# A change to a kernel

A Trainium2 kernel in Tile. Each change is traced through the code before it is run; then its result is given, and at the end why.

## The inputs

From the reference program:

~~~python
D_MODEL = 1024
BATCH = 1
SEQ = 2048
DEPTH = 1
HEAD_A = 64
N_HEADS_A = 8
C_A = N_HEADS_A * HEAD_A
R_DECAY = 64
R_ICLR = 64
R_VRES = 32
GN_EPS = HEAD_A * 1e-5
C_B = 512
CONV_W = 3
C_C = 512
POOL_WINDOWS = (2, 4, 8, 16)
N_POOL_GROUPS = 4
G_C = C_C // N_POOL_GROUPS
N_BRANCH = 3
BRANCH_W = 512
NORM_EPS = 1e-6
N_RWKV_IN = 4 * C_A + R_DECAY + R_ICLR
N_CONV_IN = 4 * C_B
N_POOL_IN = 2 * C_C
N_GATE_IN = N_BRANCH * D_MODEL
N_IN = N_RWKV_IN + N_CONV_IN + N_POOL_IN + N_GATE_IN
kernel_name = 'hybrid_rwkv7_shortconv_pool_gated_parallel'
_drawn_inputs = setup_inputs
def setup_inputs(seed: int = 0) -> dict:
    key = jax.random.key(seed)
    ks = iter(jax.random.split(key, 32))
    nrm = lambda shape, scale: scale * jax.random.normal(next(ks), shape, jnp.float32)
    uni = lambda shape, lo, hi: jax.random.uniform(next(ks), shape, jnp.float32, lo, hi)
    L = DEPTH
    Lv = DEPTH - 1
    return {
        'x': nrm((BATCH, SEQ, D_MODEL), 1.0),
        'pre_norm_w': 1.0 + nrm((L, D_MODEL), 0.1),
        'post_norm_w': 1.0 + nrm((L, D_MODEL), 0.1),
        'w_in': nrm((L, D_MODEL, N_IN), D_MODEL ** -0.5),
        'mu_shift': uni((L, N_RWKV_IN), 0.0, 1.0),
        'rwkv_w0': uni((L, C_A), -6.0, -1.0),
        'rwkv_w_up': nrm((L, R_DECAY, C_A), 0.1 * R_DECAY ** -0.5),
        'rwkv_a0': nrm((L, C_A), 0.1),
        'rwkv_a_up': nrm((L, R_ICLR, C_A), R_ICLR ** -0.5),
        'rwkv_k_k': 0.85 + nrm((L, C_A), 0.05),
        'rwkv_k_a': 1.0 + nrm((L, C_A), 0.05),
        'rwkv_r_k': nrm((L, N_HEADS_A, HEAD_A), 0.1),
        'rwkv_gn_w': 1.0 + nrm((L, C_A), 0.1),
        'rwkv_gn_b': nrm((L, C_A), 0.02),
        'vres_down': nrm((Lv, D_MODEL, R_VRES), D_MODEL ** -0.5),
        'vres_mu': uni((Lv, R_VRES), 0.0, 1.0),
        'vres_v0': nrm((Lv, C_A), 0.1),
        'vres_up': nrm((Lv, R_VRES, C_A), R_VRES ** -0.5),
        'conv_w': nrm((L, CONV_W, C_B), CONV_W ** -0.5),
        'pool_w': nrm((L, N_POOL_GROUPS, G_C, G_C), G_C ** -0.5),
        'pool_scale': 1.0 + nrm((L, C_C), 0.1),
        'w_branch': nrm((L, N_BRANCH, BRANCH_W, D_MODEL), BRANCH_W ** -0.5),
        'w_out': nrm((L, D_MODEL, D_MODEL), D_MODEL ** -0.5),
    }
def setup_inputs(seed=0):
    import zlib
    import numpy as np
    out = dict(_drawn_inputs(seed))
    spreads = {}
    factors = {'rwkv_w_up': 33.002, 'rwkv_a0': 4.165, 'rwkv_k_k': 8.262, 'rwkv_gn_b': 7.843}
    for name, (base, spread) in spreads.items():
        noise = np.random.default_rng([zlib.crc32(name.encode()), seed]).standard_normal(out[name].shape)
        drawn = base * np.exp(spread * noise) if base else spread * noise
        out[name] = __import__('jax').numpy.asarray(drawn.astype(out[name].dtype))
    for name, factor in factors.items():
        out[name] = (out[name] * factor).astype(out[name].dtype)
    return out
~~~

## The kernel

This version passes the check below. Parts that the changes do not touch are left out, as marked.

~~~python
import math
from contextlib import ExitStack
import concourse.bass as bass
import concourse.tile as tile
from concourse import mybir
from concourse.masks import make_identity
from concourse._compat import with_exitstack
F32 = mybir.dt.float32
F32R = mybir.dt.float32r
BF16 = mybir.dt.bfloat16
AF = mybir.ActivationFunctionType
ALU = mybir.AluOpType
AX = mybir.AxisListType
PSUM = bass.MemoryType.PSUM
P = 128
D = 1024
T = 2048
TH = 1024
BLK = 512
HK = 4
OPS = ("B11", "B21", "T2", "T1", "T3", "B22", "T4")
NB = TH // BLK
KT = D // P
C_A = 512
NCT = 4
N_RWKV = 4 * C_A + 128
OFF_CONV = N_RWKV
OFF_POOL = OFF_CONV + 4 * 512
OFF_GATE = OFF_POOL + 2 * 512
GN_EPS = 64 * 1e-5
NORM_EPS = 1e-6
WINDOWS = (2, 4, 8, 16)
DECAY = math.exp(-0.5)
V_MU = 0
V_W0 = 17
V_A0 = 21
V_KK = 25
V_KA = 29
V_RK = 33
V_GNW = 37
V_GNB = 41
V_CONV = 45
V_PS = 57
V_N = 61
@with_exitstack
def trunk_kernel(ctx, tc, x, pre_norm_w, post_norm_w, w_in, mu_shift, rwkv_w0, rwkv_w_up,
# ... lines 47 to 49 left out
    pe, act, dve, pool, sp = nc.tensor, nc.scalar, nc.vector, nc.gpsimd, nc.sync
# ... lines 51 to 56 left out
    cst = ctx.enter_context(tc.tile_pool(name="cst", bufs=1))
    hp_ = ctx.enter_context(tc.tile_pool(name="hT", bufs=7))
    wp = ctx.enter_context(tc.tile_pool(name="wp", bufs=3))
    wk = ctx.enter_context(tc.tile_pool(name="wk", bufs=6))
    xp = ctx.enter_context(tc.tile_pool(name="xp", bufs=3))
    rp = ctx.enter_context(tc.tile_pool(name="rp", bufs=1))
    ps = ctx.enter_context(tc.tile_pool(name="ps", bufs=4, space=PSUM))
    rD = tc.dram_tile([P, NCT, T], F32, name="rD")
    kD = tc.dram_tile([P, NCT, T], F32, name="kD")
    vD = tc.dram_tile([P, NCT, T], F32, name="vD")
    zD = tc.dram_tile([P, NCT, T], F32, name="zD")
    twD = tc.dram_tile([P, T], F32, name="twD")
    yD = [tc.dram_tile([P, NCT, T], F32, name=f"yD{n}") for n in range(3)]
    pD = tc.dram_tile([P, NCT, T], F32, name="pD")
    gD = [tc.dram_tile([KT, P, T], F32, name=f"gD{n}") for n in range(3)]
    mD = tc.dram_tile([P, KT, T], F32, name="mD")
    hD = {o: tc.dram_tile([P, HK, BLK], F32, name=f"hD{o}") for o in OPS}
    wD = {o: tc.dram_tile([P, HK, BLK], F32, name=f"wD{o}") for o in OPS if o[0] == "T"}
    hR = {(0, 0): hD["B11"], (1, 0): hD["B21"], (1, 1): hD["B22"],
          (0, 1): tc.dram_tile([P, HK, BLK], F32, name="hDB12")}
    def mm_bank():
        return ps.tile([P, BLK], F32, tag="mm", name="mm")
    def rk_bank():
        return ps.tile([P, BLK], F32, tag="rk", name="rk")
    def work(name):
        return wk.tile([P, BLK + 16], F32, tag="wk", name=name)
    def bc(ap, axis, n):
        u = ap.unsqueeze(axis)
        shape = list(u.shape)
        shape[axis] = n
        return u.to_broadcast(shape)
    last_x, last_lo = [None], [None]
    def load_x(j, n):
        xt = rp.tile([P, D], F32, tag=("XA", "BK", "GB", "BKs")[n % 4], name="xt")
        last_x[0] = sp.dma_start(xt, xT[j * P:(j + 1) * P, :]).ins
        return xt
    ident = cst.tile([P, P], F32, name="ident")
    make_identity(nc, ident)
    mhalf = cst.tile([P, 8], F32, name="mhalf")
    pool.memset(mhalf, -0.5)
    x0 = [load_x(0, 0), load_x(4, 1)]
    prow = rp.tile([KT, P], F32, tag="sb", name="prow")
    sp.dma_start(prow, pre_norm_w[0].rearrange("(n p) -> n p", p=P))
    x0 += [load_x(1, 2), load_x(5, 3)]
    pvec = cst.tile([P, KT], F32, name="pvec")
    vec = cst.tile([P, V_N], F32, name="vec")
    def vcol(c):
        return vec[:, c:c + 1]
    def wsplit(src):
        hi = wp.tile([P, HK, P], F32R, tag="wh", name="wh")
        act.copy(hi, src)
        lo = wp.tile([P, HK, P], F32R, tag="wl", name="wl")
        pool.tensor_tensor(lo, src, hi.bitcast(F32), ALU.subtract)
        return hi, lo
    def raw_piece(src):
        w = wp.tile([P, HK, P], F32, tag="ws", name="ws", bufs=5)
        sp.dma_start(w, src)
        return w
    def w_block(w, q, c):
        return w[q * BLK:(q + 1) * BLK, c:c + P].rearrange("(k p) n -> p k n", p=P)
    def load_w(w, c):
        return [wsplit(raw_piece(w_block(w, q, c))) for q in range(w.shape[0] // BLK)]
    def in_pair(ops, c1, c2, sink):
        return pair(ops, [w_block(w_in, q, c) for c in (c1, c2) for q in range(2)], sink)
    def product(bank, wt, op, start, stop=True):
        (hi, lo), (th, tl) = wt, op
        for k in range(HK):
            pe.matmul(bank, hi[:, k, :], th[k], start=start and k == 0, stop=False, skip_group_check=True)
            pe.matmul(bank, hi[:, k, :], tl[k], start=False, stop=False, skip_group_check=True)
            pe.matmul(bank, lo[:, k, :], th[k], start=False, stop=stop and k == HK - 1, skip_group_check=True)
    sums = [pool]
    def pair(ops, blocks, sink):
        a11, a21, a22, a12 = [raw_piece(blocks[n]) for n in (0, 2, 3, 1)]
        ba, bb = mm_bank(), mm_bank()
        product(ba, wsplit(a11), ops["B11"], True)
        p1 = work("p1")
        act.copy(p1[:, 16:], ba)
        sums[0].tensor_tensor(a11, a11, a21, ALU.subtract)
        yield
        product(bb, wsplit(a12), ops["B21"], True)
        dve.tensor_tensor(p1[:, 16:], p1[:, 16:], bb, ALU.add)
        s = wp.tile([P, HK, P], F32, tag="s", name="s", bufs=1)
        sums[0].tensor_tensor(s, a22, a11, ALU.subtract)
        sink(0, 0, p1[:, 16:], p1)
        yield
        product(ba, wsplit(s), ops["T2"], False)
        u2 = work("u2")
        act.copy(u2[:, 16:], ba)
        sums[0].tensor_tensor(a21, a21, a22, ALU.add)
        yield
        product(bb, wsplit(a21), ops["T1"], True)
        p5 = work("p5")
        act.copy(p5[:, 16:], bb)
        sums[0].tensor_tensor(a12, a12, s, ALU.subtract)
        yield
        product(ba, wsplit(a11), ops["T3"], False)
        u3 = work("u3")
        act.copy(u3[:, 16:], ba)
        dve.tensor_tensor(u3[:, 16:], u3[:, 16:], p5[:, 16:], ALU.add)
        sink(1, 1, u3[:, 16:], u3)
        yield
        product(bb, wsplit(a12), ops["B22"], False)
        dve.tensor_tensor(u2[:, 16:], u2[:, 16:], bb, ALU.add)
        sink(0, 1, u2[:, 16:], u2)
        yield
        product(ba, wsplit(a22), ops["T4"], False)
        sink(1, 0, ba, None)
        yield
    def single(ops, c):
        a1, a2 = load_w(w_in, c)
        ba, bb = mm_bank(), mm_bank()
        product(ba, a1, ops["B11"], True)
        p1 = work("p1")
        act.copy(p1[:, 16:], ba)
        yield
        product(bb, a1, ops["T1"], True, False)
        yield
        product(bb, a2, ops["B22"], False)
        dve.tensor_tensor(p1[:, 16:], p1[:, 16:], bb, ALU.add)
        yield
        product(ba, a2, ops["B21"], False)
        yield
        return [ba, p1[:, 16:]]
# ... lines 180 to 195 left out
    def new_op(o):
        hi = hp_.tile([P, HK, BLK], F32R, tag="hh", name=f"h{o}")
        lo = hp_.tile([P, HK, BLK], F32R, tag="hl", name=f"l{o}")
        return [hi[:, k, :] for k in range(HK)], [lo[:, k, :] for k in range(HK)]
    def spare_op(o):
        hi = rp.tile([P, HK, BLK], F32R, tag="XA", name=f"h{o}")
        lo = [rp.tile([P, 2, BLK], F32R, tag=t, name=f"l{o}") for t in ("BK", "GB")]
        return [hi[:, k, :] for k in range(HK)], [lo[k // 2][:, k % 2, :] for k in range(HK)]
    def fill_op(op, k, t, eng):
        act.copy(op[0][k], t)
        eng.tensor_tensor(op[1][k], t, op[0][k].bitcast(F32), ALU.subtract)
    def normalise(xs):
        ss = xp.tile([P, 4], F32, tag="ss", name="ss")
        for q, xt in enumerate(xs):
            act.activation(rk_bank(), xt, AF.Square, accum_out=ss[:, q:q + 1])
        rstd(ss)
        for xt in xs:
            dve.tensor_scalar(xt, xt, ss[:, 3:4], None, ALU.mult)
    def transposed(xt, q, o):
        bank = rk_bank()
        for k in range(HK):
            pe.transpose(bank[:, k * P:(k + 1) * P], xt[:, k * P:(k + 1) * P], ident)
        dve.tensor_tensor(o.rearrange("p (k t) -> p k t", k=HK), bank.rearrange("p (k t) -> p k t", k=HK),
                          bc(pvec[:, q * HK:(q + 1) * HK], 2, P), ALU.mult)
    LO = [pool if c == "p" else dve for c in "pdpdppddddd"]
    def first_ops(x0):
        ops = {o: (hp_.tile([P, HK, BLK], F32R, tag="hh", name=f"h{o}"),
                   hp_.tile([P, HK, BLK], F32R, tag="hl", name=f"l{o}")) for o in OPS}
# ... lines 224 to 227 left out
        tiles = {}
        def fetch(j):
            for b in range(2):
                jj = j + 4 * b
                xt = xs[jj] if jj in xs else load_x(jj, 2 * j + b)
                tiles[j, b] = [xt[:, q * BLK:(q + 1) * BLK] for q in range(2)]
                normalise(tiles[j, b])
        fetch(0)
        for j in range(4):
            B = {}
# ... lines 238 to 245 left out
            def put(o, t, eng):
                hi, lo = ops[o]
                t3 = t.rearrange("p (k t) -> p k t", k=HK)
                act.copy(hi[:, :, c0], t3)
                ins = eng.tensor_tensor(lo[:, :, c0], t3, hi[:, :, c0].bitcast(F32), ALU.subtract).ins
                if eng is pool:
                    last_lo[0] = ins
# ... lines 253 to 283 left out
    def stage_sums(block, dst):
        for k in range(2 * HK):
            k, cs = k // 2, slice(k % 2 * 256, k % 2 * 256 + 256)
            B = {}
# ... lines 288 to 299 left out
        def __init__(self, order, load, ahead):
            self.order, self.load, self.ahead = list(order), load, ahead
        def __getitem__(self, o):
            while self.order and (o in self.order or self.ahead):
                if o not in self.order and len(self) - self.index(o) > self.ahead:
                    break
                n = self.order.pop(0)
                self[n] = self.load(n)
            return super().__getitem__(o)
        def index(self, o):
            return list(self).index(o)
    early = {}
    def prefetch_op(o, ks):
        for k in ks:
            t = early[o, k] = work("hB")[:, :BLK]
            sp.dma_start(t, hD[o][:, k, :])
    def load_op(o):
        op = new_op(o)
        for k in range(HK):
            if (o, k) not in early:
                prefetch_op(o, [k])
            fill_op(op, k, early[o, k], dve)
        return op
    def rstd(ss):
        pool.tensor_tensor(ss[:, 2:3], ss[:, 0:1], ss[:, 1:2], ALU.add)
        pool.tensor_scalar(ss[:, 2:3], ss[:, 2:3], 1.0 / D, NORM_EPS, ALU.mult, ALU.add)
        pool.tensor_tensor(ss[:, 3:4], ss[:, 2:3], mhalf[:, 0:1], ALU.pow)
    def rwkv_cols(half, c, b, val):
        t0 = half * TH + b * BLK
        pm = work("pm")
        dve.tensor_copy(pm[:, 0:1], shc[:, c:c + 1])
        act.activation(pm[:, 1:BLK + 1], val, AF.Copy, scale=vcol(V_MU + c))
        dve.tensor_copy(shc[:, c:c + 1], pm[:, BLK:BLK + 1])
        sh = pm[:, 0:BLK]
        dve.scalar_tensor_tensor(sh, val, omu[:, c:c + 1], sh, ALU.mult, ALU.add)
        kind, i = divmod(c, NCT)
        if kind == 4:
            act.activation(sh[0:64], sh[0:64], AF.Tanh)
            sp.dma_start(twD[:, t0:t0 + BLK], sh)
            return
        if kind == 3:
            sh = silu2(sh)
        sp.dma_start((rD, kD, vD, zD)[kind][:, i, t0:t0 + BLK], sh)
    def rwkv_pair(half, h, c):
        later = []
        def sink(e, b, val, _):
            if (e, b) == (1, 1):
                later.append(val)
                return
            rwkv_cols(half, c + e, b, val)
            if e == 1:
                rwkv_cols(half, c + 1, 1, later[0])
        yield from in_pair(h, c * P, (c + 1) * P, sink)
    def rwkv_single(half, h, c):
        for b, val in enumerate((yield from single(h, c * P))):
            rwkv_cols(half, c, b, val)
    def el(name):
        return rp.tile([P, 8, 65], F32, tag="e", name=name, bufs=9)
    def flat(t):
        return t.rearrange("p a b -> p (a b)")[:, :BLK]
    def it(t):
        return flat(t).rearrange("p (i t) -> p i t", i=NCT)
    def ct(t):
        return flat(t).rearrange("p (a t) -> p a t", t=64)
    def c4(ap):
        return ap.rearrange("p (i c) t -> p i c t", c=2)
    def half_of(h):
        return slice(h * 64, h * 64 + 64)
    def rwkv_group(g):
        t0 = g * P
        r, k, v = el("r"), el("k"), el("v")
        tw = rp.tile([P, P], F32, tag="twd", name="twd")
        sp.dma_start(tw, twD[:, t0:t0 + P])
        for t, d in ((k, kD), (v, vD), (r, rD)):
            sp.dma_start(it(t), d[:, :, t0:t0 + P])
        yield 1
        bw, ba = rk_bank(), rk_bank()
        for i in range(NCT):
            pe.matmul(bw[:, i * P:(i + 1) * P], lora[0:64, i * P:(i + 1) * P], tw[0:64, :], start=True, stop=True)
        for i in range(NCT):
            pe.matmul(ba[:, i * P:(i + 1) * P], lora[64:128, i * P:(i + 1) * P], tw[64:128, :], start=True, stop=True)
        sw, ta = el("sw"), el("ta")
        kk, sq = el("kk"), el("sq")
        dve.tensor_tensor(it(kk), it(k), bc(vec[:, V_KK:V_KK + 4], 2, P), ALU.mult)
        act.activation(flat(sq), flat(kk), AF.Square)
        for i in range(NCT):
            act.activation(it(sw)[:, i], bw[:, i * P:(i + 1) * P], AF.Tanh, bias=hw0[:, i:i + 1], scale=0.5)
        for i in range(NCT):
            act.activation(it(ta)[:, i], ba[:, i * P:(i + 1) * P], AF.Tanh, bias=ha0[:, i:i + 1], scale=0.5)
        yield 1
        bs = rk_bank()
        for a in range(2 * NCT):
            for h in range(2):
                hs = half_of(h)
                pe.matmul(bs[hs, a:a + 1], ct(sq)[hs, a], blockones[hs, h * 64:h * 64 + 1], start=True, stop=True)
        bv = rk_bank()
        bv4 = bv.rearrange("p (c i v) -> p c i v", c=2, i=NCT)
        for c in range(2):
            for i in range(NCT):
                for h in range(2):
                    pe.matmul(bv4[half_of(1 - h), c, i], c4(ct(v))[half_of(h), i, c], ident[half_of(h), half_of(h)],
                              start=True, stop=True)
        dve.tensor_scalar(flat(sw), flat(sw), 1.0, None, ALU.add)
        S = el("S")
        dve.tensor_tensor_scan(flat(S), smask, flat(sw), 0.0, ALU.mult, ALU.add)
        m = rp.tile([P, 3, 8], F32, tag="gst", name="gst")
        rs = m[:, 2]
        dve.tensor_scalar(rs, bs[:, :8], 1e-24, None, ALU.max)
        dve.reciprocal(rs, rs)
        EG, EN = el("EG"), el("EN")
        pool.memset(EG[:, :, 0:1], 1.0)
        act.activation(EG[:, :, 1:65], ct(S), AF.Exp, scale=-0.5 * DECAY)
        act.activation(ct(EN), ct(S), AF.Exp, scale=0.5 * DECAY)
        for c in range(2):
            for h in range(2):
                for kind in range(2):
                    act.copy(stk[c][kind][half_of(1 - h), h], bv4[half_of(1 - h), c])
        yield 1
        f = el("f")
        for i in range(NCT):
            dve.tensor_scalar(it(f)[:, i], it(ta)[:, i], hka[:, i:i + 1], hkb[:, i:i + 1], ALU.mult, ALU.add)
        dve.tensor_tensor(flat(f), flat(f), flat(k), ALU.mult)
        BK = rp.tile([P, 2 * NCT, P], F32, tag="BK", name="BK")
# ... lines 423 to 429 left out
        XA = rp.tile([P, 2, NCT, 2, P], F32, tag="XA", name="XA")
        for h in range(2):
            hs = half_of(h)
            dve.scalar_tensor_tensor(XA[hs, h, :, :, 0:64], c4(ct(kk))[hs], -1.0, c4(EG[:, :, 0:64])[hs],
                                     ALU.mult, ALU.mult)
            dve.tensor_tensor(XA[hs, h, :, :, 64:128], c4(ct(r))[hs], c4(EG[:, :, 1:65])[hs], ALU.mult)
        for i in range(NCT):
            dve.scalar_tensor_tensor(it(r)[:, i], it(r)[:, i], qrk[:, i:i + 1], it(f)[:, i], ALU.mult, ALU.mult)
        yield 3
        GB = rp.tile([P, NCT, 2, P], F32, tag="GB", name="GB")
        for c in range(2):
            for h in range(2):
                hs, os_ = half_of(h), half_of(1 - h)
                bg = rk_bank()
                for i in range(NCT):
                    pe.matmul(bg[:, i * P:(i + 1) * P], BK[hs, 2 * i + c, :],
                              XA[hs, h, i, c, :], start=True, stop=True)
                g3 = bg.rearrange("p (i t) -> p i t", i=NCT)
                dve.tensor_tensor(GB[hs, :, c, :], g3[hs], bc(gmask[hs, :], 1, NCT), ALU.mult)
                dve.tensor_tensor(XA[os_, h, :, c, :], g3[os_], bc(gmask[os_, :], 1, NCT), ALU.mult)
            yield 1
        gn = GB.rearrange("p i c t -> p (i c) t")[:, :, 0:64]
        dve.tensor_tensor(gn, gn, bc(rs, 2, 64), ALU.mult)
        nd = tc.dram_tile([4, 2 * NCT, 32, 32], F32, name=f"nd{g}")
        for q in range(4):
            b2 = q % 2
            sp.dma_start(nd[q].rearrange("a s t -> s a t"),
                         GB[q * 32:q * 32 + 32].rearrange("p i c t -> p (i c) t")[:, :, b2 * 32:b2 * 32 + 32])
        BKs = rp.tile([P, 2, 2 * NCT, 64], F32, tag="BKs", name="BKs")
        for h in range(2):
            bt = rk_bank()
            for a in range(2 * NCT):
                pe.transpose(bt[:, a * 64:a * 64 + 64], BK[half_of(h), a, :],
                             ident[half_of(h), half_of(h)])
            act.copy(BKs[:, h].rearrange("p a k -> p (a k)"), bt)
            yield 1
        bb = rk_bank()
        pe.matmul(bb, blockones, flat(r), start=True, stop=True)
        dve.tensor_tensor(flat(v), bb, flat(v), ALU.mult)
        ndf = nd.rearrange("q a s t -> (q a) s t")
        NBt = rp.tile([P, 16, 16], F32, tag="BK", name="NB")
# ... lines 471 to 476 left out
        Tt = rp.tile([P, 8, 16], F32, tag="sa", name="Tt")
        tmp = rp.tile([P, 8, 16], F32, tag="sb", name="Ttmp")
# ... lines 479 to 492 left out
        Td = rp.tile([P, 2 * NCT, 64], F32, tag="BK", name="Td")
# ... lines 494 to 500 left out
        X = rp.tile([P, 2 * NCT, 32], F32, tag="sb", name="X")
# ... lines 502 to 513 left out
        T1 = rp.tile([P, 2 * NCT, 32], F32, tag="sc", name="T1")
# ... lines 515 to 519 left out
        b1v = b1[:, :256].rearrange("p (a t) -> p a t", a=8)
        b2v = b1[:, 256:].rearrange("p (a t) -> p a t", a=8)
        M1 = rp.tile([P, 2 * NCT, 32], F32, tag="sb", name="M1")
        lowr = [(slice(h * 64, h * 64 + 32), slice(h * 64 + 32, h * 64 + 64)) for h in range(2)]
        for h, (s0, s1) in enumerate(lowr):
            for a in range(2 * NCT):
                pe.matmul(b1v[s1, a], GB[s0, a // 2, a % 2, 32:64], T1[s0, a], start=True, stop=True,
                          tile_position=(h * 64, h * 64 + 32))
            act.copy(M1[s1], b1v[s1])
        yield 1
        for h, (s0, s1) in enumerate(lowr):
            for a in range(2 * NCT):
                pe.matmul(b2v[s0, a], M1[s1, a], TT[s1, a, 32:64], start=True, stop=True,
                          tile_position=(h * 64 + 32, h * 64))
            act.copy(TT[s0, :, 32:64], b2v[s0])
        by = rk_bank()
        by4 = by.rearrange("p (c i v) -> p c i v", c=2, i=NCT)
        ec = c4(EG)[:, :, :, 64]
        for c in range(2):
            SV, UV = stk[c]
            SN = stk[1 - c][0]
            br = rk_bank()
            r3 = br[:, :256].rearrange("p (i v) -> p i v", i=NCT)
            u3 = br[:, 256:].rearrange("p (i v) -> p i v", i=NCT)
            for i in range(NCT):
                for h in range(2):
                    pe.matmul(r3[half_of(h), i], XA[:, h, i, c, 0:64], SV[:, h, i], start=True, stop=True)
            R = rp.tile([P, NCT, 64], F32, tag="sa", name="R")
            act.copy(R, r3)
            yield 1
            for i in range(NCT):
                for h in range(2):
                    hs = half_of(h)
                    pe.matmul(u3[hs, i], TT[hs, 2 * i + c], R[hs, i], start=True, stop=True)
            rc = rs.rearrange("p (i c) -> p i c", c=2)
            for h in range(2):
                hs = half_of(h)
                dve.tensor_tensor(UV[hs, h], u3[hs], bc(rc[hs, :, c], 2, 64), ALU.mult)
            yield 1
            bS = rk_bank()
            s3 = bS[:, :256].rearrange("p (i v) -> p i v", i=NCT)
# ... lines 561 to 563 left out
            tS = rp.tile([P, NCT, 64], F32, tag="sc", name="tS")
# ... lines 565 to 569 left out
            for i in range(NCT):
                for h in range(2):
                    pe.matmul(by4[half_of(h), c, i], XA[:, h, i, c, 64:128], SV[:, h, i], start=True, stop=False)
                for h in range(2):
                    hs = half_of(h)
                    pe.matmul(by4[hs, c, i], GB[hs, i, c, 64:128], UV[hs, h, i], start=False, stop=True)
        by3 = by.rearrange("p (a v) -> p a v", a=8)
        dve.tensor_reduce(m[:, 0], by3, AX.X, ALU.add)
        dve.tensor_scalar(m[:, 0], m[:, 0], -1.0 / 64, None, ALU.mult)
        d, q = el("d"), el("q")
        dve.tensor_tensor(ct(d), by3, bc(m[:, 0], 2, 64), ALU.add)
        act.activation(flat(q), flat(d), AF.Square)
        dve.tensor_reduce(m[:, 1], ct(q), AX.X, ALU.add)
        dve.tensor_scalar(m[:, 1], m[:, 1], 1.0 / 64, GN_EPS, ALU.mult, ALU.add)
        pool.tensor_tensor(m[:, 2], m[:, 1], mhalf, ALU.pow)
# ... lines 585 to 587 left out
        yield 4
        bt = rk_bank()
        d4 = flat(d).rearrange("p (c i v) -> p c i v", c=2, i=NCT)
        for c in range(2):
            for i in range(NCT):
                for h in range(2):
                    hs = half_of(h)
                    o = i * P + c * 64
                    pe.matmul(bt[hs, o:o + 64], d4[hs, c, i], ident[hs, hs], start=True, stop=True)
        for i in range(NCT):
            act.activation(it(y)[:, i], bt[:, i * P:(i + 1) * P], AF.Identity,
                           bias=qgb[:, i:i + 1], scale=qgw[:, i:i + 1])
        dve.tensor_tensor(flat(y), flat(y), flat(v), ALU.add)
        pool.tensor_tensor(flat(y), flat(y), flat(z), ALU.mult)
        sp.dma_start(yD[0][:, :, t0:t0 + P], it(y))
        yield 1
    def silu2(val):
        t = work("silu")[:, :BLK]
        act.activation(t, val, AF.Tanh, scale=0.5)
        dve.scalar_tensor_tensor(t, t, 1.0, val, ALU.add, ALU.mult)
        return t
    def conv_tile(half, h, i):
        def col(n):
            return OFF_CONV + n * 512 + i * P
        got, ys = {}, {}
        def conv(e, b, val, _):
            got[e, b] = val
            for b in range(NB):
# ... lines 616 to 627 left out
        done = []
        def gated(e, b, val, _):
            dve.tensor_tensor(ys[b], ys[b], silu2(val) if e else val, ALU.mult)
            done.append(b)
            if done.count(b) == 2:
                t0 = half * TH + b * BLK
                sp.dma_start(yD[1][:, i, t0:t0 + BLK], ys[b])
        yield from in_pair(h, col(0), col(3), gated)
    def pool_tile(half, h, i):
        w = WINDOWS[i]
        def sink(e, b, val, u):
            t0 = half * TH + b * BLK
            if e:
                sp.dma_start(yD[2][:, i, t0:t0 + BLK], silu2(val))
                return
            dve.tensor_copy(u[:, 0:16], plc[:, i, :])
            dve.tensor_copy(plc[:, i, :], u[:, BLK:])
            bufs = [work("win0"), work("win1")]
            step, cur, n = 1, u, 0
            while step < w:
                o = bufs[n % 2]
                x0 = 2 * step - 1
                dve.tensor_tensor(o[:, x0:], cur[:, x0:], cur[:, x0 - step:BLK + 16 - step], ALU.add)
                cur = o
                step *= 2
                n += 1
            pl = bufs[n % 2]
            o = 0
            if half == 0 and b == 0:
                cnt = xp.tile([P, 16], F32, tag="cnt", name="cnt", bufs=1)
                pool.memset(cnt, 1.0 / w)
                for t in range(w - 1):
                    pool.memset(cnt[:, t:t + 1], 1.0 / (t + 1))
                dve.tensor_tensor(pl[:, 0:16], cur[:, 16:32], cnt, ALU.mult)
                dve.tensor_tensor(pl[:, 0:16], pl[:, 0:16], u[:, 16:32], ALU.subtract)
                o = 16
            dve.scalar_tensor_tensor(pl[:, o:BLK], cur[:, 16 + o:], 1.0 / w, u[:, 16 + o:], ALU.mult, ALU.subtract)
            sp.dma_start(pD[:, i, t0:t0 + BLK], pl[:, :BLK])
        yield from in_pair(h, OFF_POOL + i * P, OFF_POOL + 512 + i * P, sink)
    def mix_pooled(half):
        for i in range(NCT):
            pw = work("pw")[:, :P]
            sp.dma_start(pw, pool_w[i])
            pwh = wp.tile([P, P], F32R, tag="pwh", name="pwh", bufs=1)
            act.copy(pwh, pw)
            pwl = wp.tile([P, P], F32R, tag="pwl", name="pwl", bufs=1)
            pool.tensor_tensor(pwl, pw, pwh.bitcast(F32), ALU.subtract)
            for b in range(NB):
# ... lines 676 to 679 left out
                ph = wk.tile([P, BLK + 16], F32R, tag="wk", name="ph")[:, :BLK]
# ... lines 681 to 693 left out
    def gate_pair(half, h, n, d):
        def sink(e, b, val, tile_):
            t = work("gate")[:, :BLK] if tile_ is None else val
            act.activation(t, val, AF.Tanh, scale=0.5)
            t0 = half * TH + b * BLK
            sp.dma_start(gD[n][d + e, :, t0:t0 + BLK], t)
        yield from in_pair(h, OFF_GATE + n * D + d * P, OFF_GATE + n * D + (d + 1) * P, sink)
    def load_y(half, n, b):
        op = spare_op("y") if half and (n, b) == (1, 1) else new_op(f"y{n}")
        for i in range(NCT):
            t0 = half * TH + b * BLK
            y = more("ya") if half else work("ya")[:, :BLK]
            sp.dma_start(y, yD[n][:, i, t0:t0 + BLK])
            fill_op(op, i, y, dve)
        return op
    def more(name):
        return flat(el(name))
# ... lines 711 to 731 left out
    def wo_block(q, b, k, cs):
        r0 = q * BLK + k * P
        return w_out[r0:r0 + P, b * BLK + cs.start:b * BLK + cs.stop]
    def load_wo(o):
        op = spare_op("w") if o == "T2" else new_op(o)
        for k in range(HK):
            t = more("wo")
            if o[0] == "T":
                sp.dma_start(t, wD[o][:, k, :])
            else:
                sp.dma_start(t, wo_block(int(o[1]) - 1, int(o[2]) - 1, k, slice(0, BLK)))
            fill_op(op, k, t, dve)
        return op
    def out_pair(ops, post, j):
        xs, vals = {}, {}
        ss = [xp.tile([P, 4], F32, tag="ss", name="so") for _ in range(2)]
        for e in range(2):
            for b in range(2):
                xs[e, b] = more("xr")
                sp.dma_start(xs[e, b], xT[(j + e) * P:(j + e + 1) * P, b * BLK:(b + 1) * BLK])
        def sink(e, b, val, _):
            vals[e, b] = val
            act.activation(rk_bank(), val, AF.Square, accum_out=ss[e][:, b:b + 1])
            if (e, 1 - b) not in vals:
                return
            rstd(ss[e])
            for b in range(2):
                es = slice(b * BLK, (b + 1) * BLK)
                val = vals[e, b]
                o = val if (e, b) != (1, 0) else work("o")[:, :BLK]
                dve.scalar_tensor_tensor(o, val, ss[e][:, 3:4], post[:, es], ALU.mult, ALU.mult)
                dve.tensor_tensor(xs[e, b], xs[e, b], o, ALU.add)
                sp.dma_start(outT[(j + e) * P:(j + e + 1) * P, es], xs[e, b])
        def m_block(q, e):
            return mD[:, q * HK:(q + 1) * HK, (j + e) * P:(j + e + 1) * P]
        yield from pair(ops, [m_block(q, e) for e in range(2) for q in range(2)], sink)
    class Side:
        def __init__(self, gen, rate):
            self.gen, self.rate = gen, rate
            self.credit = 0.0
            self.done = False
        def advance(self):
            self.credit += self.rate
            while self.credit >= 1 and not self.done:
                self.credit -= 1
                if next(self.gen, 0) == 0:
                    self.done = True
        def finish(self):
            for _ in self.gen:
                pass
            self.done = True
    def groups(gs):
        for g in gs:
            for n in rwkv_group(g):
                for _ in range(n):
                    yield
    def run(gen, *sides):
        for _ in gen:
            for side in sides:
                side.advance()
    def first_proj(half, h, *sides):
        for c in (4, 6, 0, 2, 8, 10, 12, 14):
            if c == 0:
                run(rwkv_single(half, h, 16), *sides)
            if half == 0 and c == 4:
                with tc.issue_after(last_x[0]), tc.issue_after(last_lo[0]):
                    run(rwkv_pair(half, h, c), *sides)
            else:
                run(rwkv_pair(half, h, c), *sides)
    ops = first_ops(x0)
    vrow = rp.tile([P, P], F32, tag="sa", name="vrow")
# ... lines 803 to 812 left out
    dvec = cst.tile([P, 61], F32, name="dvec")
    used = [0]
    def derived(c, n, s1, s2):
        t = dvec[:, used[0]:used[0] + n]
        used[0] += n
        dve.tensor_scalar(t, vec[:, c:c + n], s1, s2, ALU.mult, ALU.add)
        return t
    omu = derived(V_MU, 17, -1.0, 1.0)
    hw0 = derived(V_W0, 4, 0.5, 0.0)
    ha0 = derived(V_A0, 4, 0.5, 0.0)
# ... lines 823 to 829 left out
    blockones = cst.tile([P, P], F32, name="blockones")
    pool.memset(blockones, 0.0)
    pool.memset(blockones[0:64, 0:64], 1.0)
    pool.memset(blockones[64:128, 64:128], 1.0)
    lora = cst.tile([P, C_A], F32, name="lora")
    sp.dma_start(lora[0:64, :], rwkv_w_up[0])
    sp.dma_start(lora[64:128, :], rwkv_a_up[0])
    gmask = cst.tile([P, P], BF16, name="gmask")
    pool.memset(gmask, 1.0)
    for h in range(2):
        for part, base in ((0, -1), (1, 0)):
            sl = gmask[h * 64:h * 64 + 64, part * 64:part * 64 + 64]
            pool.affine_select(out=sl, in_=sl, pattern=[[1, 64]], compare_op=ALU.is_ge, fill=0.0,
                               base=base, channel_multiplier=-1)
    smask = cst.tile([P, BLK], BF16, name="smask")
    pool.memset(smask, 1.0)
    pool.memset(smask.rearrange("p (c t) -> p c t", t=64)[:, :, 0:1], 0.0)
    tinit = cst.tile([P, 8, 16], BF16, name="tinit")
# ... lines 848 to 852 left out
    LT = cst.tile([P, 2 * NCT, 32], F32, name="LT")
    pool.memset(LT, 0.0)
    shc = cst.tile([P, 17], F32, name="shc")
    pool.memset(shc, 0.0)
    cvc = cst.tile([P, NCT, 2], F32, name="cvc")
    pool.memset(cvc, 0.0)
    plc = cst.tile([P, NCT, 16], F32, name="plc")
    pool.memset(plc, 0.0)
    stk = [[cst.tile([P, 2, NCT, 64], F32, name=f"stk{c}{k}") for k in range(2)] for c in range(2)]
    pool.memset(stk[0][0], 0.0)
    TT = cst.tile([P, 2 * NCT, 64], F32, name="TT")
# ... lines 864 to 869 left out
    for half in range(2):
# ... lines 871 to 892 left out
    for half in range(2):
# ... lines 894 to 899 left out
    sums[0] = dve
    post = rp.tile([P, D], F32, tag="BKs", name="post")
# ... lines 902 to 904 left out
_INS = ["x", "pre_norm_w", "post_norm_w", "w_in", "mu_shift", "rwkv_w0", "rwkv_w_up", "rwkv_a0", "rwkv_a_up",
        "rwkv_k_k", "rwkv_k_a", "rwkv_r_k", "rwkv_gn_w", "rwkv_gn_b", "conv_w", "pool_w", "pool_scale",
        "w_branch", "w_out"]
def kernel(**inputs):
# ... lines 909 to 913 left out
    for name in _INS:
        a = _np.ascontiguousarray(inputs[name])
        arrays[f"in_{name}"] = a
        args.append(nc.dram_tensor(f"in_{name}", a.shape, mybir.dt.from_np(a.dtype), kind="ExternalInput").ap())
    args.append(nc.dram_tensor("out", (1, T, D), F32, kind="ExternalOutput").ap())
# ... lines 919 to 923 left out
~~~

## The check

Each version is built for the chip and then run in the instruction-level simulator with its race detector on. The run must end, and the outputs must be finite and agree with the reference within bounds. A version can fail by a data race, a semaphore race, a deadlock, NaN or inf, wrong values, a read of memory that it has not written, or a refusal by the build. The simulator fills memory that was never written with NaN and refuses most reads of bytes that still belong to an earlier tile. Tile gives a tile its slot at its first write; tiles of one tag take their slots in the order in which the code first writes them, while other ready work may be reordered; a deadlock over slots is found when the kernel is built.

## Change 1, to the kernel above

~~~diff
--- before.py
+++ after.py
@@ -65,7 +65,7 @@
     kD = tc.dram_tile([P, NCT, T], F32, name="kD")
     vD = tc.dram_tile([P, NCT, T], F32, name="vD")
     zD = tc.dram_tile([P, NCT, T], F32, name="zD")
-    twD = tc.dram_tile([P, T], F32, name="twD")
+    loraD = [tc.dram_tile([P, NCT, T], F32, name=f"lora{n}D") for n in range(2)]
     yD = [tc.dram_tile([P, NCT, T], F32, name=f"yD{n}") for n in range(3)]
     pD = tc.dram_tile([P, NCT, T], F32, name="pD")
     gD = [tc.dram_tile([KT, P, T], F32, name=f"gD{n}") for n in range(3)]
@@ -85,6 +85,8 @@
         shape = list(u.shape)
         shape[axis] = n
         return u.to_broadcast(shape)
+    def half_of(h):
+        return slice(h * 64, h * 64 + 64)
     last_x, last_lo = [None], [None]
     def load_x(j, n):
         xt = rp.tile([P, D], F32, tag=("XA", "BK", "GB", "BKs")[n % 4], name="xt")
@@ -124,7 +126,7 @@
             pe.matmul(bank, hi[:, k, :], th[k], start=start and k == 0, stop=False, skip_group_check=True)
             pe.matmul(bank, hi[:, k, :], tl[k], start=False, stop=False, skip_group_check=True)
             pe.matmul(bank, lo[:, k, :], th[k], start=False, stop=stop and k == HK - 1, skip_group_check=True)
-    sums = [pool]
+    sums = [pool, pool, pool, pool]
     def pair(ops, blocks, sink):
         a11, a21, a22, a12 = [raw_piece(blocks[n]) for n in (0, 2, 3, 1)]
         ba, bb = mm_bank(), mm_bank()
@@ -136,18 +138,18 @@
         product(bb, wsplit(a12), ops["B21"], True)
         dve.tensor_tensor(p1[:, 16:], p1[:, 16:], bb, ALU.add)
         s = wp.tile([P, HK, P], F32, tag="s", name="s", bufs=1)
-        sums[0].tensor_tensor(s, a22, a11, ALU.subtract)
+        sums[1].tensor_tensor(s, a22, a11, ALU.subtract)
         sink(0, 0, p1[:, 16:], p1)
         yield
         product(ba, wsplit(s), ops["T2"], False)
         u2 = work("u2")
         act.copy(u2[:, 16:], ba)
-        sums[0].tensor_tensor(a21, a21, a22, ALU.add)
+        sums[2].tensor_tensor(a21, a21, a22, ALU.add)
         yield
         product(bb, wsplit(a21), ops["T1"], True)
         p5 = work("p5")
         act.copy(p5[:, 16:], bb)
-        sums[0].tensor_tensor(a12, a12, s, ALU.subtract)
+        sums[3].tensor_tensor(a12, a12, s, ALU.subtract)
         yield
         product(ba, wsplit(a11), ops["T3"], False)
         u3 = work("u3")
@@ -335,8 +337,7 @@
         kind, i = divmod(c, NCT)
         if kind == 4:
             act.activation(sh[0:64], sh[0:64], AF.Tanh)
-            sp.dma_start(twD[:, t0:t0 + BLK], sh)
-            return
+            return sh
         if kind == 3:
             sh = silu2(sh)
         sp.dma_start((rD, kD, vD, zD)[kind][:, i, t0:t0 + BLK], sh)
@@ -351,10 +352,28 @@
                 rwkv_cols(half, c + 1, 1, later[0])
         yield from in_pair(h, c * P, (c + 1) * P, sink)
     def rwkv_single(half, h, c):
+        up = wp.tile([P, HK, P], F32, tag="ws", name="up", bufs=5)
+        for n, w in enumerate((rwkv_w_up, rwkv_a_up)):
+            sp.dma_start(up[half_of(n)], w[0].rearrange("k (i n) -> k i n", i=NCT))
+        uh, ul = wsplit(up)
         for b, val in enumerate((yield from single(h, c * P))):
-            rwkv_cols(half, c, b, val)
+            t0 = half * TH + b * BLK
+            sh = rwkv_cols(half, c, b, val)
+            th, tl = [wk.tile([P, BLK + 16], F32R, tag="wk", name="tw")[:, :BLK] for _ in range(2)]
+            act.copy(th, sh)
+            dve.tensor_tensor(tl, sh, th.bitcast(F32), ALU.subtract)
+            for n, bias in enumerate((hw0, ha0)):
+                ns = half_of(n)
+                for i in range(NCT):
+                    bank = mm_bank()
+                    pe.matmul(bank, uh[ns, i, :], th[ns], start=True, stop=False)
+                    pe.matmul(bank, uh[ns, i, :], tl[ns], start=False, stop=False)
+                    pe.matmul(bank, ul[ns, i, :], th[ns], start=False, stop=True)
+                    o = work("lo")[:, :BLK]
+                    act.activation(o, bank, AF.Tanh, bias=bias[:, i:i + 1], scale=0.5)
+                    sp.dma_start(loraD[n][:, i, t0:t0 + BLK], o)
     def el(name):
-        return rp.tile([P, 8, 65], F32, tag="e", name=name, bufs=9)
+        return rp.tile([P, 8, 65], F32, tag="e", name=name, bufs=10)
     def flat(t):
         return t.rearrange("p a b -> p (a b)")[:, :BLK]
     def it(t):
@@ -363,48 +382,33 @@
         return flat(t).rearrange("p (a t) -> p a t", t=64)
     def c4(ap):
         return ap.rearrange("p (i c) t -> p i c t", c=2)
-    def half_of(h):
-        return slice(h * 64, h * 64 + 64)
     def rwkv_group(g):
         t0 = g * P
-        r, k, v = el("r"), el("k"), el("v")
-        tw = rp.tile([P, P], F32, tag="twd", name="twd")
-        sp.dma_start(tw, twD[:, t0:t0 + P])
-        for t, d in ((k, kD), (v, vD), (r, rD)):
+        r, k, v, sw, ta = el("r"), el("k"), el("v"), el("sw"), el("ta")
+        for t, d in ((k, kD), (sw, loraD[0]), (ta, loraD[1]), (v, vD), (r, rD)):
             sp.dma_start(it(t), d[:, :, t0:t0 + P])
         yield 1
-        bw, ba = rk_bank(), rk_bank()
-        for i in range(NCT):
-            pe.matmul(bw[:, i * P:(i + 1) * P], lora[0:64, i * P:(i + 1) * P], tw[0:64, :], start=True, stop=True)
-        for i in range(NCT):
-            pe.matmul(ba[:, i * P:(i + 1) * P], lora[64:128, i * P:(i + 1) * P], tw[64:128, :], start=True, stop=True)
-        sw, ta = el("sw"), el("ta")
         kk, sq = el("kk"), el("sq")
         dve.tensor_tensor(it(kk), it(k), bc(vec[:, V_KK:V_KK + 4], 2, P), ALU.mult)
         act.activation(flat(sq), flat(kk), AF.Square)
-        for i in range(NCT):
-            act.activation(it(sw)[:, i], bw[:, i * P:(i + 1) * P], AF.Tanh, bias=hw0[:, i:i + 1], scale=0.5)
-        for i in range(NCT):
-            act.activation(it(ta)[:, i], ba[:, i * P:(i + 1) * P], AF.Tanh, bias=ha0[:, i:i + 1], scale=0.5)
         yield 1
         bs = rk_bank()
-        for a in range(2 * NCT):
-            for h in range(2):
-                hs = half_of(h)
-                pe.matmul(bs[hs, a:a + 1], ct(sq)[hs, a], blockones[hs, h * 64:h * 64 + 1], start=True, stop=True)
+        for i in range(NCT):
+            pe.matmul(bs[:, 2 * i:2 * i + 2], it(sq)[:, i], blockones[:, 0:P:64], start=True, stop=True)
         bv = rk_bank()
-        bv4 = bv.rearrange("p (c i v) -> p c i v", c=2, i=NCT)
-        for c in range(2):
-            for i in range(NCT):
-                for h in range(2):
-                    pe.matmul(bv4[half_of(1 - h), c, i], c4(ct(v))[half_of(h), i, c], ident[half_of(h), half_of(h)],
-                              start=True, stop=True)
+        for i in range(NCT):
+            pe.transpose(bv[:, i * P:(i + 1) * P], it(v)[:, i], ident)
+        bvv = bv.rearrange("p (i h v) -> p h i v", i=NCT, h=2)
         dve.tensor_scalar(flat(sw), flat(sw), 1.0, None, ALU.add)
         S = el("S")
         dve.tensor_tensor_scan(flat(S), smask, flat(sw), 0.0, ALU.mult, ALU.add)
         m = rp.tile([P, 3, 8], F32, tag="gst", name="gst")
         rs = m[:, 2]
-        dve.tensor_scalar(rs, bs[:, :8], 1e-24, None, ALU.max)
+        rc = rs.rearrange("p (i c) -> p i c", c=2)
+        bsv = bs[:, :8].rearrange("p (i h) -> p i h", h=2)
+        for c in range(2):
+            for h in range(2):
+                dve.tensor_scalar(rc[half_of(h), :, c], bsv[half_of(c), :, h], 1e-24, None, ALU.max)
         dve.reciprocal(rs, rs)
         EG, EN = el("EG"), el("EN")
         pool.memset(EG[:, :, 0:1], 1.0)
@@ -413,7 +417,7 @@
         for c in range(2):
             for h in range(2):
                 for kind in range(2):
-                    act.copy(stk[c][kind][half_of(1 - h), h], bv4[half_of(1 - h), c])
+                    act.copy(stk[c][kind][half_of(1 - h), h], bvv[half_of(c), h])
         yield 1
         f = el("f")
         for i in range(NCT):
@@ -430,9 +434,9 @@
         XA = rp.tile([P, 2, NCT, 2, P], F32, tag="XA", name="XA")
         for h in range(2):
             hs = half_of(h)
-            dve.scalar_tensor_tensor(XA[hs, h, :, :, 0:64], c4(ct(kk))[hs], -1.0, c4(EG[:, :, 0:64])[hs],
-                                     ALU.mult, ALU.mult)
-            dve.tensor_tensor(XA[hs, h, :, :, 64:128], c4(ct(r))[hs], c4(EG[:, :, 1:65])[hs], ALU.mult)
+            x4 = XA[hs, h].rearrange("p i c t -> p i (c t)").rearrange("p i (b t) -> p i b t", t=64)
+            dve.scalar_tensor_tensor(x4[:, :, 1:3], c4(ct(kk))[hs], -1.0, c4(EG[:, :, 0:64])[hs], ALU.mult, ALU.mult)
+            dve.tensor_tensor(x4[:, :, 0:4:3], c4(ct(r))[hs], c4(EG[:, :, 1:65])[hs], ALU.mult)
         for i in range(NCT):
             dve.scalar_tensor_tensor(it(r)[:, i], it(r)[:, i], qrk[:, i:i + 1], it(f)[:, i], ALU.mult, ALU.mult)
         yield 3
@@ -445,23 +449,23 @@
                     pe.matmul(bg[:, i * P:(i + 1) * P], BK[hs, 2 * i + c, :],
                               XA[hs, h, i, c, :], start=True, stop=True)
                 g3 = bg.rearrange("p (i t) -> p i t", i=NCT)
-                dve.tensor_tensor(GB[hs, :, c, :], g3[hs], bc(gmask[hs, :], 1, NCT), ALU.mult)
-                dve.tensor_tensor(XA[os_, h, :, c, :], g3[os_], bc(gmask[os_, :], 1, NCT), ALU.mult)
+                dve.tensor_tensor(GB[hs, :, c, :], g3[hs], bc(gmask[hs, c * 64:c * 64 + P], 1, NCT), ALU.mult)
+                dve.tensor_tensor(XA[os_, h, :, c, :], g3[os_], bc(gmask[os_, c * 64:c * 64 + P], 1, NCT), ALU.mult)
             yield 1
-        gn = GB.rearrange("p i c t -> p (i c) t")[:, :, 0:64]
-        dve.tensor_tensor(gn, gn, bc(rs, 2, 64), ALU.mult)
+        gn = GB.rearrange("p i c t -> p i (c t)")[:, :, 64:192].rearrange("p i (c t) -> p i c t", c=2)
+        dve.tensor_tensor(gn, gn, bc(rc, 3, 64), ALU.mult)
         nd = tc.dram_tile([4, 2 * NCT, 32, 32], F32, name=f"nd{g}")
         for q in range(4):
             b2 = q % 2
-            sp.dma_start(nd[q].rearrange("a s t -> s a t"),
-                         GB[q * 32:q * 32 + 32].rearrange("p i c t -> p (i c) t")[:, :, b2 * 32:b2 * 32 + 32])
+            for c in range(2):
+                sp.dma_start(nd[q].rearrange("(i c) s t -> s i c t", c=2)[:, :, c],
+                             gn[q * 32:q * 32 + 32, :, c, b2 * 32:b2 * 32 + 32])
         BKs = rp.tile([P, 2, 2 * NCT, 64], F32, tag="BKs", name="BKs")
-        for h in range(2):
+        for n in range(2):
             bt = rk_bank()
-            for a in range(2 * NCT):
-                pe.transpose(bt[:, a * 64:a * 64 + 64], BK[half_of(h), a, :],
-                             ident[half_of(h), half_of(h)])
-            act.copy(BKs[:, h].rearrange("p a k -> p (a k)"), bt)
+            for a in range(NCT):
+                pe.transpose(bt[:, a * P:a * P + P], BK[:, n * NCT + a, :], ident)
+            act.copy(BKs[:, :, n * NCT:(n + 1) * NCT], bt.rearrange("p (a h k) -> p h a k", a=NCT, h=2))
             yield 1
         bb = rk_bank()
         pe.matmul(bb, blockones, flat(r), start=True, stop=True)
@@ -523,7 +527,7 @@
         lowr = [(slice(h * 64, h * 64 + 32), slice(h * 64 + 32, h * 64 + 64)) for h in range(2)]
         for h, (s0, s1) in enumerate(lowr):
             for a in range(2 * NCT):
-                pe.matmul(b1v[s1, a], GB[s0, a // 2, a % 2, 32:64], T1[s0, a], start=True, stop=True,
+                pe.matmul(b1v[s1, a], gn[s0, a // 2, a % 2, 32:64], T1[s0, a], start=True, stop=True,
                           tile_position=(h * 64, h * 64 + 32))
             act.copy(M1[s1], b1v[s1])
         yield 1
@@ -532,32 +536,32 @@
                 pe.matmul(b2v[s0, a], M1[s1, a], TT[s1, a, 32:64], start=True, stop=True,
                           tile_position=(h * 64 + 32, h * 64))
             act.copy(TT[s0, :, 32:64], b2v[s0])
-        by = rk_bank()
-        by4 = by.rearrange("p (c i v) -> p c i v", c=2, i=NCT)
+        yt = el("yt")
         ec = c4(EG)[:, :, :, 64]
         for c in range(2):
             SV, UV = stk[c]
             SN = stk[1 - c][0]
-            br = rk_bank()
-            r3 = br[:, :256].rearrange("p (i v) -> p i v", i=NCT)
-            u3 = br[:, 256:].rearrange("p (i v) -> p i v", i=NCT)
+            by = rk_bank()
+            by4 = by.rearrange("p (i h v) -> p i h v", i=NCT, h=2)
+            bu = rk_bank()
+            u3 = bu[:, :256].rearrange("p (i v) -> p i v", i=NCT)
+            s3 = bu[:, 256:].rearrange("p (i v) -> p i v", i=NCT)
             for i in range(NCT):
                 for h in range(2):
-                    pe.matmul(r3[half_of(h), i], XA[:, h, i, c, 0:64], SV[:, h, i], start=True, stop=True)
+                    pe.matmul(by4[:, i, h], XA[:, h, i, c, :], SV[:, h, i], start=True, stop=False,
+                              skip_group_check=True)
             R = rp.tile([P, NCT, 64], F32, tag="sa", name="R")
-            act.copy(R, r3)
+            for h in range(2):
+                act.copy(R[half_of(h)], by4[half_of(1 - c), :, h])
             yield 1
             for i in range(NCT):
                 for h in range(2):
                     hs = half_of(h)
                     pe.matmul(u3[hs, i], TT[hs, 2 * i + c], R[hs, i], start=True, stop=True)
-            rc = rs.rearrange("p (i c) -> p i c", c=2)
             for h in range(2):
                 hs = half_of(h)
                 dve.tensor_tensor(UV[hs, h], u3[hs], bc(rc[hs, :, c], 2, 64), ALU.mult)
             yield 1
-            bS = rk_bank()
-            s3 = bS[:, :256].rearrange("p (i v) -> p i v", i=NCT)
             for i in range(NCT):
                 for h in range(2):
                     pe.matmul(s3[half_of(h), i], BKs[:, h, 2 * i + c], UV[:, h, i], start=True, stop=True)
@@ -569,15 +573,14 @@
             yield 1
             for i in range(NCT):
                 for h in range(2):
-                    pe.matmul(by4[half_of(h), c, i], XA[:, h, i, c, 64:128], SV[:, h, i], start=True, stop=False)
-                for h in range(2):
                     hs = half_of(h)
-                    pe.matmul(by4[hs, c, i], GB[hs, i, c, 64:128], UV[hs, h, i], start=False, stop=True)
-        by3 = by.rearrange("p (a v) -> p a v", a=8)
-        dve.tensor_reduce(m[:, 0], by3, AX.X, ALU.add)
+                    pe.matmul(by4[half_of(c), i, h], GB[hs, i, c, c * 64:c * 64 + 64], UV[hs, h, i], start=False,
+                              stop=True, skip_group_check=True)
+            act.copy(flat(yt)[half_of(c)], by[half_of(c)])
+        dve.tensor_reduce(m[:, 0], ct(yt), AX.X, ALU.add)
         dve.tensor_scalar(m[:, 0], m[:, 0], -1.0 / 64, None, ALU.mult)
-        d, q = el("d"), el("q")
-        dve.tensor_tensor(ct(d), by3, bc(m[:, 0], 2, 64), ALU.add)
+        d, q = yt, el("q")
+        dve.tensor_tensor(ct(d), ct(d), bc(m[:, 0], 2, 64), ALU.add)
         act.activation(flat(q), flat(d), AF.Square)
         dve.tensor_reduce(m[:, 1], ct(q), AX.X, ALU.add)
         dve.tensor_scalar(m[:, 1], m[:, 1], 1.0 / 64, GN_EPS, ALU.mult, ALU.add)
@@ -587,13 +590,8 @@
         sp.dma_start(it(z), zD[:, :, t0:t0 + P])
         yield 4
         bt = rk_bank()
-        d4 = flat(d).rearrange("p (c i v) -> p c i v", c=2, i=NCT)
-        for c in range(2):
-            for i in range(NCT):
-                for h in range(2):
-                    hs = half_of(h)
-                    o = i * P + c * 64
-                    pe.matmul(bt[hs, o:o + 64], d4[hs, c, i], ident[hs, hs], start=True, stop=True)
+        for i in range(NCT):
+            pe.transpose(bt[:, i * P:(i + 1) * P], it(d)[:, i], ident)
         for i in range(NCT):
             act.activation(it(y)[:, i], bt[:, i * P:(i + 1) * P], AF.Identity,
                            bias=qgb[:, i:i + 1], scale=qgw[:, i:i + 1])
@@ -831,13 +829,10 @@
     pool.memset(blockones, 0.0)
     pool.memset(blockones[0:64, 0:64], 1.0)
     pool.memset(blockones[64:128, 64:128], 1.0)
-    lora = cst.tile([P, C_A], F32, name="lora")
-    sp.dma_start(lora[0:64, :], rwkv_w_up[0])
-    sp.dma_start(lora[64:128, :], rwkv_a_up[0])
-    gmask = cst.tile([P, P], BF16, name="gmask")
+    gmask = cst.tile([P, 3 * 64], BF16, name="gmask")
     pool.memset(gmask, 1.0)
     for h in range(2):
-        for part, base in ((0, -1), (1, 0)):
+        for part, base in ((0, 0), (1, -1), (2, 0)):
             sl = gmask[h * 64:h * 64 + 64, part * 64:part * 64 + 64]
             pool.affine_select(out=sl, in_=sl, pattern=[[1, 64]], compare_op=ALU.is_ge, fill=0.0,
                                base=base, channel_multiplier=-1)
@@ -897,7 +892,7 @@
         if half == 0:
             side.finish()
     wo = Lazy(OPS, load_wo, 1)
-    sums[0] = dve
+    sums[:] = [dve] * 4
     post = rp.tile([P, D], F32, tag="BKs", name="post")
     sp.dma_start(post, post_norm_w[0].partition_broadcast(P))
     for j in range(0, T // P, 2):
~~~

### Trace

1. Hunks in order.
- `twD` is replaced by `loraD[0..1]`, each [128,4,2048] in DRAM.
- `half_of` moves up. `sums` becomes four entries, all `pool`, later all `dve`.
- `rwkv_cols` returns `sh` for kind 4.
- `rwkv_single` adds `up` (tag ws), `uh`/`ul` (wh, wl), `th`/`tl`/`o` (wk), 16 mm banks and stores to `loraD`. Tag e goes from 9 to 10 slots.
- `rwkv_group` loads `sw`, `ta` from `loraD`; `bw`, `ba`, `twd` go. `bs` and `bv` use full 128-row operands; `rs` and `stk` are filled across partition halves.
- `XA` columns become [r0, kk0, kk1, r1]; the `gmask` window, `gn` and the `nd` stores follow.
- `BKs` comes from full transposes; `b1v` reads `gn`.
- Per chunk: rk banks `by` and `bu`; `R` is copied from `by4`; a second matmul group adds into `by4`; `yt` is new.
- The final `bt` comes from transposes. `lora` is removed; `gmask` is 192 wide.

2. Do slots run out in `rwkv_single`? Tag wh has 3 slots: `uh`, then the hi parts of `a1` and `a2`. That is exactly 3, and wl is the same. Tag ws holds `up` and two pieces out of 5. Tag wk has 6: `p1`, `pm`, `th`, `tl` are live at b=0, leaving two for `o`. Tag mm has 4, and `ba` is freed once `rwkv_cols` has read it. No printed line forms a cycle. The caller in lines 871 to 892 is left out.

3. Space per partition: +2080 (e), +128 (`gmask`), −2048 (`lora`), −512 (`twd`), net −352 bytes. PSUM stays at two tags of 4 banks.

4. LoRA values. `up[0:64]` is `rwkv_w_up`, `up[64:128]` is `rwkv_a_up`, so both halves are written before `wsplit`. `uh[ns, i, :]` is [64,128] and `th[ns]` is [64,512] on the same partitions. Each (n,i) takes its own `mm_bank()` with start, add, add, so row tiles 0 and 64 never share a live bank. Both b, both n and four i cover every `loraD` column of the half that `rwkv_group` reads.

5. `bs` and `rs`. `it(sq)[:, i]` has columns (c,t), and `blockones[:, 0:P:64]` picks columns 0 and 64, one per head. So `bs[(c,t), 2i+h]` is the squared norm of head h. `rc[half_of(h), :, c]` reads `bsv[half_of(c), :, h]` and restores the old [(h,t), (i,c)] layout; the four (c,h) trips write all of `rs`. The source is PSUM on VectorE with one tensor input. The Trainium skill does not say that a 64-partition shift between input and output is refused here.

6. `bv`: the transpose gives partitions (c,t) and columns (i,h,v). `bvv[half_of(c), h]` is [64,4,64], the shape of `stk[c][kind][half_of(1-h), h]`. Indices agree.

7. `XA` and masks. `x4[:, :, 1:3]` takes kk for c=0,1; `0:4:3` puts r in blocks 0 and 3. Chunk 0 is [r,kk], chunk 1 is [kk,r]. The `gmask` bases are (0,−1,0): window 0:128 gives (0,−1), window 64:192 gives (−1,0), so kk meets the strict mask both times. `gn` at columns 64:192 is both kk blocks, and `GB[..., c*64:c*64+64]` is the r block. Lines 471 to 519, which may read `GB` in the old layout, are left out.

8. `BKs[:, :, n*4:(n+1)*4]` takes `bt` viewed as (h,a,k); n=0,1 cover all eight a. `by4[:, i, h]` has partitions equal to the 128 `XA` columns, so kk results lie in `half_of(1-c)`, read into `R`, and r results in `half_of(c)`.

9. Do the written-bits of `by` survive to the second group? The first loop issues eight matmuls, all `start=True`, each on 128 partitions and 64 columns: (0,0) at 0:64, (2,0) at 256:320, (3,1) at 448:512. The Trainium skill, "PSUM — Partial Sum Buffer", states that such a matmul clears the bits of the whole bank on the quadrants it writes, and that a later matmul without the flag overwrites where the bit is clear. After (3,1) only columns 448:512 are marked. The copy into `R` reads data, not bits, and is right. The `start=False` group then overwrites columns 0:448 and adds only at 448:512. Seven of eight heads lose the `XA`·`SV` term of y. `skip_group_check=True` is set on both groups. The result is finite and wrong on every schedule. The removed lines put each `start=False` pair directly after its own `start=True` pair, in separate quadrants.

10. Neighbours of that second group on TensorE. `GB[hs, ...]` and `UV[hs, h, i]` have 64 rows starting at partition 0 for h=0 and at 64 for h=1: two row tiles of one tiling mode. The output is `by4[half_of(c), i, h]`. For c=0: (0,0) is row tile 0, partitions 0:64, columns 0:64; (0,1) is row tile 64, partitions 0:64, columns 64:128; (1,0) returns to row tile 0; the last, (3,1), is row tile 64 at 448:512. For c=1 the same happens on partitions 64:128. The removed line wrote `by4[hs, c, i]`, which gave each row tile its own quadrants.

11. Does anything order these writes? They address disjoint columns, and none reads the output of another. Their inputs `UV`, `GB` are finished before the `s3` matmuls or earlier. Tile gives two TensorE instructions on one PSUM tile queue order only, with no semaphore. The Trainium skill, "TensorE: Matmul & The Clock Gate", states that matmuls in distinct row groups run concurrently, a few nanoseconds apart. The PSUM page states that two writes from different row tiles of one tiling mode into one bank and quadrant raise the collision error from 4 fp32 columns up; these have 64. The conflict is in the program itself, at group 0, chunk 0.

12. Remaining places. In `bu`, `u3[hs, i]` keeps row tile h on quadrants h, and `s3` follows the VectorE read of `u3` through `UV`. At most `by` and `bu` are held of 4 rk slots. `flat(yt)` is written in both halves before `tensor_reduce`. The layout (c,t) by (i,h,v) transposes to (h,v) by (c,t), as `it(y)[:, i]` expects. Tag e gains `yt` in place of `d`, live earlier, with one more slot.

13. Weighing. No printed line points to a build refusal or a slot cycle. Two faults sit in the same eight matmuls. The lost accumulation of step 9 is certain, but shows only when outputs are compared after the run. The unordered row-tile writes of steps 10 and 11 also exist on every schedule, and are met in the first `rwkv_group`, during the run. The forecast is a PSUM bank conflict on `by`; should it go unreported, wrong values follow.

Verdict before the run: it fails with a data race (chance of passing: 2 in 100).

### Result

The version failed with a data race.

~~~text
PsumBankConflict: PSUM bank conflict (core 0): PE WRITE(rk_2699) and the earlier PE WRITE(rk_2699) both use PSUM bank 3, partitions 0-31, and nothing orders them: the earlier instruction is PE instruction #1240 and engine PE is only synchronized with PE instructions through #1235. PSUM collision: two Tensor Engine matmuls from different row tiles (stationary operands at SBUF partitions 0 and 64, tiling mode 64x64) write the same PSUM bank quadrant (partitions 0-63 and 0-63) without ordering. The PE array runs different row tiles of one tiling mode concurrently; on trn2 this is NRT error 1004 (PSUM_COLLISION) at 4 or more fp32 columns per matmul and silently wrong sums at 1-2 columns.
Prior Instruction I-2801 :  PE Matmult wait:S[DVE_49]>=313 out=[dt.float32@rk_2699_set:[[512, 64], [1, 64]]] in=[dt.float32@stk01_492_set:[[512, 64], [1, 64]], dt.float32@GB_2213_set:[[1024, 64], [1, 64]]] start_tensor_calc=False stop_tensor_calc=True tile_size=(64, 64) tile_position=(0, 0) 
Current Instruction I-2802 :  PE Matmult out=[dt.float32@rk_2699_set+64:[[512, 64], [1, 64]]] in=[dt.float32@stk01_492_set+33024:[[512, 64], [1, 64]], dt.float32@GB_2213_set+65536:[[1024, 64], [1, 64]]] start_tensor_calc=False stop_tensor_calc=True tile_size=(64, 64) tile_position=(64, 0) 
~~~

## Trying a fix

Steps 10 and 11 found this fault: I-2801 (`tile_position=(0, 0)`) and I-2802 (`(64, 0)`) are heads 0 and 1 of the `GB`·`UV` loop, unordered on `rk_2699`. Each head needs its own bank. Step 9's cleared bits need one `start=True` per bank.

~~~diff
--- before.py
+++ after.py
@@ -542,6 +542,5 @@
             SV, UV = stk[c]
             SN = stk[1 - c][0]
-            by = rk_bank()
-            by4 = by.rearrange("p (i h v) -> p i h v", i=NCT, h=2)
+            by4 = [rk_bank()[:, :256].rearrange("p (i v) -> p i v", i=NCT) for _ in range(2)]
             bu = rk_bank()
             u3 = bu[:, :256].rearrange("p (i v) -> p i v", i=NCT)
@@ -549,9 +548,9 @@
             for i in range(NCT):
                 for h in range(2):
-                    pe.matmul(by4[:, i, h], XA[:, h, i, c, :], SV[:, h, i], start=True, stop=False,
+                    pe.matmul(by4[h][:, i], XA[:, h, i, c, :], SV[:, h, i], start=i == 0, stop=False,
                               skip_group_check=True)
             R = rp.tile([P, NCT, 64], F32, tag="sa", name="R")
             for h in range(2):
-                act.copy(R[half_of(h)], by4[half_of(1 - c), :, h])
+                act.copy(R[half_of(h)], by4[h][half_of(1 - c)])
             yield 1
             for i in range(NCT):
@@ -575,7 +574,9 @@
                 for h in range(2):
                     hs = half_of(h)
-                    pe.matmul(by4[half_of(c), i, h], GB[hs, i, c, c * 64:c * 64 + 64], UV[hs, h, i], start=False,
+                    pe.matmul(by4[h][half_of(c), i], GB[hs, i, c, c * 64:c * 64 + 64], UV[hs, h, i], start=False,
                               stop=True, skip_group_check=True)
-            act.copy(flat(yt)[half_of(c)], by[half_of(c)])
+            yc = flat(yt)[half_of(c)].rearrange("p (i h v) -> p i h v", i=NCT, h=2)
+            for h in range(2):
+                act.copy(yc[:, :, h], by4[h][half_of(c)])
         dve.tensor_reduce(m[:, 0], ct(yt), AX.X, ALU.add)
         dve.tensor_scalar(m[:, 0], m[:, 0], -1.0 / 64, None, ALU.mult)
~~~

In the second group row tile 0 now writes only head 0's bank and row tile 64 only head 1's. The first matmul in each bank clears all four quadrants, and the other three overwrite disjoint clear columns, so the second group adds everywhere. A chunk holds three of the four rk banks instead of two; a deadlock would need left-out code holding two across a yield, which looks unlikely. A layout error in the left-out lines could still appear as wrong values. Chance of passing: 83 in 100.

The patched version passed the check.

The run confirms that nothing in the patched version trips the check, and that the left-out code leaves room for a third `rk` bank per chunk, which the forecast had guessed. It was not run on a chip. "Each head needs its own bank" was too strict: each bank holds the four heads of one row tile, and ordering the writes of the two row tiles would also remove the collision. The patch cures the fault and keeps the change's layout; it gives up one spare bank and splits the copy into `yt` in two. The bank split and `start=i == 0` were tested together, so neither is proven alone.

## Why change 1 failed

The rule that decides the case is in the message and in the Trainium skill, "PSUM — Partial Sum Buffer": unordered writes from different row tiles of one tiling mode into one bank and quadrant collide, with error 1004 from 4 fp32 columns up. These writes have 64 columns, so a chip would be harmed too (not run). Before the change `by4[hs, c, i]` gave each row tile its own quadrants, and each adding pair directly followed its own `start=True` pair, which protected the written-bits.

The trace in hindsight. Steps 10 and 11 decided it, and the run bears them out. The message stops at the first pair of the second group.

Steps 2 and 7 rested on left-out lines. The build and the run up to the conflict settle the slot count and show the partition shift of step 5 accepted; the pass of the patched version bears out the layout of step 7.

Step 9's lost accumulation was never shown: the failing run stopped at I-2802, before any output was compared, and the patched version changes those flags.

To carry over. When a change moves a matmul's PSUM output so that its partitions no longer follow the operand's row half, list row tile, tiling mode, bank and quadrant for neighbouring matmuls: two row tiles of one tiling mode need different banks or quadrants, or something that orders their writes. When several groups share a bank and a quadrant, check that no later `start=True` there falls between a group's first write and its adding write.
